# A change to a kernel

A Trainium2 kernel in Tile. Each change is traced through the code before it is run; then its result is given, and at the end why.

## The inputs

From the reference program:

~~~python
D_MODEL = 1024
BATCH = 1
SEQ = 512
DEPTH = 1
DEC_BATCH = 8
DEC_SEQ = 4
PAST_LEN = 1024
PAGE_SIZE = 128
D_CONV = D_MODEL
CONV_W = 3
N_HEADS = 16
HEAD_DIM = 64
N_KV = 4
GROUP = N_HEADS // N_KV
CMP_BLOCK = 32
CMP_STRIDE = 16
SEL_BLOCK = 64
N_SEL = 16
WINDOW = 512
D_PHI = 2 * HEAD_DIM
Q_BLOCK = 128
D_FF = ((8 * D_MODEL // 3 + 255) // 256) * 256
KV_W = N_KV * HEAD_DIM
IN_SIZES = (D_CONV, D_CONV, D_CONV, N_HEADS * HEAD_DIM, KV_W, KV_W, KV_W, KV_W, KV_W, KV_W, 3 * N_HEADS, 2 * D_MODEL)
IN_COLS = 3 * D_CONV + N_HEADS * HEAD_DIM + 6 * KV_W + 3 * N_HEADS + 2 * D_MODEL
EPS = 1e-6
NEG = -1e30
FORCE_BONUS = 1e3
kernel_name = 'hybrid_shortconv_nsa_alibi_adaln_step'
~~~

The reference program's inputs, by name, type and shape:

~~~text
x_prompt: float32 [1, 512, 1024]
x_sample: float32 [8, 4, 1024]
c_prompt: float32 [1, 1024]
c_sample: float32 [8, 1024]
cache_cmp: float32 [1, 80, 128, 2, 4, 64]
cache_sel: float32 [1, 80, 128, 2, 4, 64]
cache_win: float32 [1, 8, 512, 2, 4, 64]
state_conv: float32 [1, 8, 2, 1024]
page_table: int32 [8, 8]
w_ada: float32 [1, 1024, 6144]
b_ada: float32 [1, 6144]
norm1: float32 [1, 1024]
w_in: float32 [1, 1024, 7728]
w_conv: float32 [1, 3, 1024]
b_conv: float32 [1, 1024]
w_out_conv: float32 [1, 1024, 1024]
pe_cmp: float32 [1, 2, 32, 64]
w_phi1: float32 [1, 2, 2048, 128]
w_phi2: float32 [1, 2, 128, 64]
w_o_nsa: float32 [1, 1024, 1024]
w_out: float32 [1, 1024, 1024]
norm2: float32 [1, 1024]
w_gate: float32 [1, 1024, 2816]
w_up: float32 [1, 1024, 2816]
w_down: float32 [1, 2816, 1024]
norm_f: float32 [1024]
~~~

## The kernel

This version passes the check below. Parts that the changes do not touch are left out, as marked.

~~~python
from contextlib import ExitStack
from types import SimpleNamespace
import numpy as np
import concourse.bass as bass
import concourse.tile as tile
from concourse import mybir
from concourse.masks import make_identity
F32 = mybir.dt.float32
F32R = mybir.dt.float32r
I32 = mybir.dt.int32
AF = mybir.ActivationFunctionType
ALU = mybir.AluOpType
AX = mybir.AxisListType
PSUM = bass.MemoryType.PSUM
DRAM = bass.MemoryType.DRAM
D = 1024
KC = 8
TP = 512
TS = 32
NT = TP + TS
# ... lines 21 to 25 left out
N_PHYS = 80
NG = 4
R = 4
DH = 64
FF = 2816
FC = FF // 128
NEG = -1e30
EPS = 1e-6
# ... lines 34 to 39 stand in the diff
C_MERGE = 5680
SLOPES = [2.0 ** (-8.0 * (h + 1) / 16) for h in range(16)]
def _tables():
    p = np.arange(128)
    f = np.float32
    x = np.arange(512)
    d = (x[None, :] - 384) - p[:, None]
    dist = np.where(d <= 0, d, NEG)
# ... lines 48 to 50 left out
    cv = (16 * c + 31 <= q) & (c <= 30)
    cd = np.where(cv, -(q - 16.0 * c - 15.5), NEG).reshape(128, 128)
# ... lines 53 to 62 left out
    b2, gp, g2, r, t = p // 64, p // 32 % 2, p // 16 % 2, p // 4 % 4, p % 4
# ... lines 64 to 73 left out
    bp = np.arange(4)[None, :, None]
    kb = (np.arange(32) // 4)[None, None, :]
    ks = (np.arange(32) % 4)[None, None, :]
    ok = (kb == 2 * bp + b2[:, None, None]) & (ks <= t[:, None, None])
    tnew = np.where(ok, -sl[:, :, None] * (t[:, None, None] - ks), NEG).reshape(128, 128)
    idx = np.broadcast_to(np.arange(16), (128, 16))
    rsum = (b2[:, None] == b2) & (head[:, None] // 4 == head // 4) & (t[:, None] == t)
# ... lines 81 to 85 left out
def _slabs():
    r = np.arange(1024).reshape(8, 128)
    d = {}
    def add(key, src, rows, c0, n):
        d[key] = (src, rows, np.arange(c0, c0 + n))
    for v in range(2):
        d["phi", v] = ("w_phi1", np.arange(2048).reshape(16, 128) + 2048 * v, np.arange(128))
    for s in range(24):
        add(("ada", s), "w_ada", r, s * 256, 256)
    for ty in range(3):
        for v in range(2):
            add(("kv", ty, v), "w_in", r, C_KV + ty * 512 + v * 256, 256)
    add(("gate",), "w_in", r, C_GATE, 128)
    def quarters(key, src, cols):
        d[key] = (src, np.concatenate([r, r]), np.concatenate([np.tile(c, (8, 1)) for c in cols]))
    for gp in range(2):
        for rp in range(2):
# ... lines 103 to 109 stand in the diff
        add(("oc", k2), "w_out_conv", r, k2 * 256, 256)
        p = np.arange(128)
        j = np.arange(8)
        rows = (2 * (j[:, None] // 4) + p[None, :] // 64) * 256 + (j[:, None] % 4) * 64 + p[None, :] % 64
        add(("o", k2), "w_o_nsa", rows, k2 * 256, 256)
        add(("out", k2), "w_out", r, k2 * 256, 256)
        for ph, (c0, n) in enumerate(PHASES):
            add(("dn", ph, k2), "w_down", np.arange(c0 * 128, (c0 + n) * 128).reshape(n, 128), k2 * 256, 256)
    for c2 in range(FC // 2):
        for n, w in (("fg", "w_gate"), ("fu", "w_up")):
            if c2 == 0:
                add((n, c2), w, r, 0, 256)
# ... lines 122 to 124 left out
SLABS = _slabs()
SLAB_AT = {k: i for i, k in enumerate(SLABS)}
# ... lines 127 to 131 left out
def build(tc, a, o):
    nc = tc.nc
    sync, act, dve, pool, pe = nc.sync, nc.scalar, nc.vector, nc.gpsimd, nc.tensor
    top = ExitStack()
    def mkpool(stack, name, space=None, side="left"):
        if space is DRAM:
            return stack.enter_context(tc.tile_pool(name=name, bufs=1, space=DRAM))
        if space is PSUM:
            return stack.enter_context(tc.tile_pool(name=name, bufs=1, space=PSUM))
        return stack.enter_context(tc.tile_pool(name=name, bufs=1, side=side, reuse_waits="tile"))
    cst = mkpool(top, "cst")
    wpool = mkpool(top, "wpool")
    ps = mkpool(top, "ps", space=PSUM)
    dr = mkpool(top, "dr", space=DRAM)
    def lin_ps(nm):
        return ps.tile([128, 512], F32, tag="g", bufs=5, name=nm)
    def tp_ps(nm):
        return ps.tile([128, 512], F32, tag="g", bufs=5, name=nm)
    def s_ps(nm):
        return ps.tile([128, 512], F32, tag="sc", bufs=2, name=nm)
    def acc_ps(nm):
        return ps.tile([128, 512], F32, tag="acc", bufs=1, name=nm)
    uid = [0]
    def nm(s):
        uid[0] += 1
        return f"{s}_{uid[0]}"
    alt = [0]
    def evac(out, in_):
        alt[0] ^= 1
        if alt[0]:
            act.activation(out, in_, AF.Copy)
# ... lines 163 to 177 left out
        return wpool.tile([128, 2048], F32, tag="raw", bufs=3, name=nm(n))
# ... lines 179 to 190 left out
    def slab(*key):
        nk, ncol = len(SLABS[key][1]), SLABS[key][2].shape[-1]
        v = raw_tile("raw")[:, 0:nk * ncol]
        last_slab[0] = queue(lambda: sync.dma_start(v, a["wt"][SLAB_AT[key], :, 0:nk * ncol]))
        return v.rearrange("p (k f) -> p k f", k=nk)
    def split(view, nk=8, perm=None):
        wh = wpool.tile([128, 8, 128], F32R, tag="wh", bufs=2, name=nm("wh"))
# ... lines 198 to 201 left out
        act.activation(oh, view, AF.Copy)
# ... lines 203 to 208 left out
    def linear(w, x, ev):
        wh, wl = w
        xh, xl = x
        for hf in range(2):
            p = lin_ps(nm("lin"))[:, 0:HW[hf]]
            for k in range(KC):
                mm3(p, wh, wl, xh[:, k, hcols(hf)], xl[:, k, hcols(hf)], k, k == 0, k == KC - 1)
            ev(hf, p)
    def linear_gen(w, x, ev):
        wh, wl = w
        xh, xl = x
        for hf in range(2):
            p = lin_ps(nm("lin"))[:, 0:HW[hf]]
            for k in range(KC):
                mm3(p, wh, wl, xh[:, k, hcols(hf)], xl[:, k, hcols(hf)], k, k == 0, k == KC - 1)
                if k == KC - 1:
                    ev(hf, p)
                if k % 4 == 3:
                    yield
    Q = (slice(0, WH), slice(WH, NT))
    kq = (slice(0, 4), slice(4, 8))
    def blocks(x, k, q):
        return tuple(x[n][:, kq[k], Q[q]] for n in range(2))
    def seven(o_, ww, wlp, wsp, behind=None, dma_behind=None):
        wi, ns, late = [0], [0], [iter(())]
        hooks = iter(o_.splits)
# ... lines 235 to 251 left out
        def wslab(*key, summed=0):
            raw = slab(*key)
            y, z = (wsp.tile([128, 8, 128], F32, tag="ws", bufs=3, name=nm("ws")) for _ in range(2))
            if summed:
                src = lambda i: a["wt"][SLAB_AT[key], :, 512 * i:512 * i + 512]
# ... lines 257 to 262 left out
        def prepare(slabs):
            raw, y, z, _ = slabs
# ... lines 265 to 272 left out
        def wpair(slabs, out, ready=None):
# ... lines 274 to 308 left out
            def rest():
                product(pA, W3, 0, o_.T4, False)
                out(1, 0, pA, None)
                yield
                product(pC, WZ, 4, o_.B22, False)
                out(0, 1, pC, s2)
                yield
            late[0] = rest()
            yield
        return SimpleNamespace(wsplit=wsplit, wslab=wslab, wpair=wpair, late=late, prepare=prepare)
    def hcols(hf):
        return slice(*HS[hf])
    def to_hilo(src, hi, lo):
        act.activation(hi, src, AF.Copy)
        return dve.tensor_sub(lo, src, hi.bitcast(F32))
    n1T, n2T, nfT = vec[:, 0:8], vec[:, 8:16], vec[:, 16:24]
    badaT, bconvT = vec[:, 24:72], vec[:, 72:80]
    wconvT = vec[:, 80:104].rearrange("p (k c) -> p k c", k=3)
# ... lines 327 to 329 left out
    def mod_slab(s, v=None):
# ... lines 331 to 337 left out
        act.activation(m4, p[:, 0:128], AF.Copy)
        if modp:
            modp.pop()()
        modp.append(lambda: mod_fin(s, m4))
    modp = []
    def mod_fin(s, m4):
# ... lines 344 to 346 left out
        dst = modT[:, 2 * s:2 * s + 2, :]
        bb = badaT[:, 2 * s:2 * s + 2].rearrange("p (h x) -> p h x", x=1).broadcast_to([128, 2, 9])
        dve.tensor_add(dst, qv[:, 0, :, 0:9], bb)
        dve.tensor_add(dst, qv[:, 1, :, 0:9], dst)
    def tcol(j):
        return slice(TS + j * 128, TS + j * 128 + 128) if j < 4 else slice(0, TS)
# ... lines 353 to 355 left out
    def inv_from_sums(sums, hf, tp_):
# ... lines 357 to 361 left out
        if isinstance(sums, list):
            parts = [(t, w_, c, c + 1) for t, (c, _, w_) in zip(sums, half_toks(hf))]
        for t, w_, a0, a1 in parts:
            dve.tensor_scalar(m[0:w_, a0:a1], t[0:w_, a0:a1], 1.0 / D, EPS, ALU.mult, ALU.add)
# ... lines 366 to 368 left out
        dve.scalar_tensor_tensor(y, u, 1.5, y, ALU.add, ALU.mult)
        return y
    def square_acc(x, k, hf, acc, tp_, first, bufs=2):
        if first:
            act.activation(acc, x[:, k, hcols(hf)], AF.Square)
        else:
            sq = tp_.tile([128, 288], F32, tag="sq", bufs=bufs, name=nm("sq"))[:, 0:HW[hf]]
            return act.activation(sq, x[:, k, hcols(hf)], AF.Square), dve.tensor_add(acc, acc, sq)
    def tok_sums(acc, hf, acc2=None):
# ... lines 378 to 384 left out
    def inv_bcast(iv, hf, tp_, dg=None, inv=None):
# ... lines 386 to 393 left out
        act.activation(inv, p, AF.Copy)
        return inv
    last_mod = [None]
    def modulate(x, inv, A, sh, hi, lo, hf, tp_, full=None):
        c0 = TS if hf == 0 else 288
        cs = slice(c0, c0 + 256)
        for k in range(KC):
            u = tp_.tile([128, 256], F32, tag="md_u", bufs=2, name=nm("md_u"))
            dve.scalar_tensor_tensor(u, x[:, k, cs], A[:, k, 0:1], inv[:, HW[hf] - 256:HW[hf]], ALU.mult, ALU.mult)
            if full is None:
                act.activation(hi[:, k, cs], u, AF.Identity, bias=sh[:, k, 0:1])
                dve.scalar_tensor_tensor(lo[:, k, cs], u, sh[:, k, 0:1], hi[:, k, cs].bitcast(F32), ALU.add, ALU.subtract)
            else:
                act.activation(full[:, k, cs], u, AF.Identity, bias=sh[:, k, 0:1])
                last_mod[0] = to_hilo(full[:, k, cs], hi[:, k, cs], lo[:, k, cs])
            if hf == 0 and k == 0:
                t = tp_.tile([128, KC, TS], F32, tag="md_s", bufs=1, name=nm("md_s")) if full is None else full[:, :, 0:TS]
                t4 = t.rearrange("p k (b t) -> p k b t", t=4)
                bc = lambda z: z[:, :, 1:9].rearrange("p k (b x) -> p k b x", x=1).broadcast_to([128, KC, 8, 4])
                dve.tensor_mul(t, x[:, :, 0:TS], inv[:, 0:TS].rearrange("p (x n) -> p x n", x=1).broadcast_to([128, KC, TS]))
                dve.tensor_mul(t4, t4, bc(A))
                dve.tensor_add(t4, t4, bc(sh))
                to_hilo(t, hi[:, :, 0:TS], lo[:, :, 0:TS])
            yield
# ... lines 418 to 424 left out
    base = mkpool(top, "base")
    def xbig(n):
        return base.tile([128, KC, NT], F32, tag="xbig", name=n)
    mid = ExitStack()
    mp = mkpool(mid, "mid")
    smid = ExitStack()
    sp = mkpool(smid, "smid", side="right")
    kcs = [sp.tile([128, 2, 2, 63], F32, name=f"kcs{bp}") for bp in range(4)]
    vext = sp.tile([128, 8, 256], F32, name="vext")
    gT = sp.tile([128, NT], F32, name="gT")
    qbd = sp.tile([128, 8, 2, 32], F32, name="qbd")
    kn = sp.tile([128, 2, 2, 32], F32, name="kn")
    gtok = mp.tile([128, 4, 48], F32, name="gtok")
    kcd = mp.tile([128, 4, 32], F32, name="kcd")
    vcp = mp.tile([128, 256], F32, name="vcp")
# ... lines 440 to 445 stand in the diff
    ptr = mp.tile([1, 64], I32, name="ptr")
    ptv = a["page_table"].rearrange("(x b) g -> x (b g)", x=1)
    queue(lambda: sync.dma_start(ptr, ptv))
    p0 = ExitStack()
    wphip = mkpool(p0, "wphi", side="right")
    wph = [wphip.tile([128, 16, 128], F32R, name=f"wph{j}") for j in range(2)]
    wpl = [wphip.tile([128, 16, 128], F32R, name=f"wpl{j}") for j in range(2)]
    hp = wphip.tile([128, HP_W], F32, name="hp")
# ... lines 454 to 457 left out
    def phi_load(v, hc=None):
        if hc is None:
            rws.append(slab("phi", v))
            return
        if hc == 0:
            rws.append(raw_tile("raw").rearrange("p (k f) -> p k f", k=16))
        part = lambda z: z.rearrange("p (s c) f -> p s (c f)", s=2)[:, :, hc * 512:hc * 512 + 512]
        queue(lambda: sync.dma_start(part(rws[v]), part(a["wt"][SLAB_AT[("phi", v)]].rearrange("p (k f) -> p k f", k=16))))
    def phi_split(v, qt):
        qs = slice(4 * qt, 4 * qt + 4)
        act.activation(wph[v][:, qs], rws[v][:, qs], AF.Copy)
# ... lines 469 to 481 left out
    gst = ExitStack()
    gat = mkpool(gst, "gat", side="right")
    gb_ = {}
    WHY = "a page table names pages of the cache"
    def pages_of(b, cache, dst, cs=slice(0, 512), pgs=range(8), eng=None):
        src = a[cache].rearrange("(n p) w -> n p w", p=128)
# ... lines 488 to 491 left out
        for pg, r in zip(pgs, regs):
            in_order(lambda: eng.dma_start(dst(pg), src[bass.ds(r, 1)].rearrange("n p w -> (n p) w")[:, cs]))
    def cmp_gather(b):
        if b == 6:
            ts = [raw_tile("gt6").rearrange("p (j w) -> p j w", j=4) for _ in range(2)]
        elif b in (2, 5, 7):
            ts = [gat.tile([128, 8, 512], F32, tag="gt", bufs=1, name=nm("gt"))]
        else:
            ts = [hpool.tile([128, KC * NT], F32, tag="h" + "hl"[b in (1, 4)], bufs=1, name=nm("gt"))[:, 0:4096].rearrange("p (j w) -> p j w", j=8)]
# ... lines 501 to 503 left out
    xst = ExitStack()
    xp = mkpool(xst, "xp", side="right")
# ... lines 506 to 508 left out
    for pgs, eng in ((range(5), None), (range(5, 8), act)):
        pages_of(0, "cache_cmp", lambda pg: gb_[0][0][:, pg, 0:256], slice(0, 256), pgs, eng)
# ... lines 511 to 514 left out
    pages_of(0, "cache_cmp", lambda pg: gb_[0][0][:, pg, 256:512], slice(256, 512))
# ... lines 516 to 520 left out
    def cmp_split(b, v, hc):
        c0 = v * 256 + hc * 128
        hi = wpool.tile([128, 8, 128], F32R, tag=("wh", "wl")[hc], bufs=2, name=nm("xh"))
        lo = gat.tile([128, 8, 128], F32R, tag="xl", bufs=4, name=nm("xl"))
        n = 8 // len(gb_[b])
        for q, t in enumerate(gb_[b]):
            raw, js = t[:, :, c0:c0 + 128], slice(n * q, n * q + n)
            last_hi[0] = act.activation(hi[:, js], raw, AF.Copy)
            last_lo[0] = dve.tensor_sub(lo[:, js], raw, hi[:, js].bitcast(F32))
        return hi, lo
    def cmp_M(v, xs_, po, early=False):
# ... lines 532 to 541 left out
        for n_, (_, _, s, w, m) in enumerate(ops):
            pe.matmul(po[:, s * 256:s * 256 + 256], lhsT=w, rhs=m, start=(n_ == 0), stop=(n_ == len(ops) - 1))
    def cmp_finish(b, v, po):
        bp, b2 = b // 2, b % 2
        pv = po.rearrange("p (s j g c) -> p s g j c", s=2, j=8, g=4)
        t1 = wphip.tile([128, 4, 8, 8], F32, tag="t1", bufs=2, name=nm("t1"))
        act.activation(t1, pv[:, 0], AF.Identity, bias=pbias[:, v:v + 1])
        dve.tensor_add(t1[:, :, :, 0:7], t1[:, :, :, 0:7], pv[:, 1, :, :, 1:8])
        dve.tensor_add(t1[:, :, 0:7, 7], t1[:, :, 0:7, 7], pv[:, 1, :, 1:8, 0])
        h1 = wphip.tile([128, 4, 63], F32, tag="h1", bufs=2, name=nm("h1"))
        act.activation(h1, t1.rearrange("p g j c -> p g (j c)")[:, :, 0:63], AF.Gelu_apprx_tanh)
        return lambda: cmp_out2(bp, b2, v, h1)
    def cmp_out2(bp, b2, v, h1):
        p = tp_ps(nm("ph2"))
        if v == 0:
# ... lines 557 to 559 left out
            evac(kcs[bp][:, :, b2, :], p[:, 0:126].rearrange("p (a c) -> p a c", a=2))
        else:
            for g in range(4):
                pe.matmul(p[0:63, g * 64:(g + 1) * 64], lhsT=h1[:, g, :], rhs=w2[:, 1, :], start=True, stop=True)
            evac(vext[0:63, 2 * bp + b2, :], p[0:63, 0:256])
# ... lines 565 to 569 left out
    dve.tensor_reduce(sel, ident.rearrange("p (a b) -> p b a", b=32)[:, 0, :], axis=AX.X, op=ALU.add)
# ... lines 571 to 627 left out
        for _ in range(3 if n < 15 else 4):
# ... lines 629 to 633 left out
    def kv_type(ty, rp, x32=None, between=()):
        between = iter(between)
        for v in range(2):
            sl = slab("kv", ty, v)
            stage = rp.tile([128, 4, 256], F32, tag="stage", bufs=1, name=nm("stage")) if v and ty else None
            for gp in range(2):
                dst = rp.tile([128, NT], F32, tag="kvT", bufs=3, name=nm("kvT"))
# ... lines 641 to 647 left out
    def kv_post(ty, v, gp, dst, stage, rp, x32):
# ... lines 649 to 655 left out
        if v == 0:
            hl = [rp.tile([128, TP], F32R, tag=f"q{n}", bufs=2, name=nm("k" + n)) for n in "hl"]
            to_hilo(dst[:, TS:NT], *hl)
            for n in range(2):
                sync.dma_start(k_dr[gp][n][:, (ty - 1) * TP:ty * TP], hl[n].bitcast(F32))
            dve.tensor_copy(kn[:, gp, ty - 1, :], dst[:, 0:TS])
            return
        p = tp_ps(nm("kvt"))
        for i in range(4):
            pe.transpose(p[:, i * 128:(i + 1) * 128], dst[:, tcol(i)], ident)
# ... lines 666 to 668 left out
        pe.transpose(sps[ty][0:32, gp * 128:gp * 128 + 128], dst[:, 0:TS], ident)
# ... lines 670 to 672 left out
        rows = rp.tile([32, 256], F32, tag="rows", bufs=1, name=nm("rows"))
        evac(rows, sps[ty][0:32, 0:256])
        q0 = 64 + 32 * (ty - 1)
        act.activation(vext[q0:q0 + 32], rows.rearrange("p (x f) -> p x f", x=1).broadcast_to([32, 8, 256]), AF.Copy)
    def cmp_prompt(v, x32, rp):
# ... lines 678 to 691 left out
        act.activation(h1[:, :, 0:31], ph.rearrange("p (g c) -> p g c", g=4)[:, :, 0:31], AF.Gelu_apprx_tanh, bias=pbias[:, v:v + 1])
        kvp.append(lambda: cmp_out(v, h1, rp))
    def cmp_out(v, h1, rp):
        p = tp_ps(nm("pph2"))
        if v == 0:
# ... lines 697 to 699 left out
            for gg in range(2):
                me, ot = slice(gg * 64, gg * 64 + 64), slice(64 - gg * 64, 128 - gg * 64)
# ... lines 702 to 709 left out
    rst = ExitStack()
    rp = mkpool(rst, "rp", side="right")
# ... lines 712 to 716 left out
    while kvp:
        kvp.pop(0)()
    rst.close()
    p0.close()
    t7st = ExitStack()
    t7p = mkpool(t7st, "t7p", side="right")
    T_ = [tuple(t7p.tile([128, 4, WH], F32R, name=f"S{i}_{n}") for n in ("hi", "lo")) for i in (1, 2, 3, 4)]
    rst = ExitStack()
    rp = mkpool(rst, "rp2", side="right")
    fq = lambda k, q: xT[:, kq[k], Q[q]]
    t0, t1 = (rp.tile([128, 4, WH], F32, tag="st", bufs=2, name=f"st{i}") for i in range(2))
    q7st = ExitStack()
    o7 = SimpleNamespace(snap_ops=[], splits=())
    h7 = seven(o7, *(mkpool(q7st, n) for n in ("ww7", "wlp7", "wsp7")))
    first = []
    def sum_12():
        dve.tensor_sub(t0, fq(0, 0), fq(0, 1))
        dve.scalar_tensor_tensor(t1, t0, -1.0, fq(1, 1), ALU.mult, ALU.subtract)
        to_hilo(t1, *T_[1])
    def sum_34():
        to_hilo(t0, *T_[0])
        first.append(h7.wslab("q", 0, 0))
        dve.scalar_tensor_tensor(t1, t1, -1.0, fq(1, 0), ALU.mult, ALU.subtract)
        t2 = rp.tile([128, 4, WH], F32, tag="st", bufs=2, name="st2")
        dve.tensor_sub(t2, fq(1, 1), fq(0, 1))
        first.append(t2)
    kv_type(2, rp, between=(sum_12, sum_34, lambda: to_hilo(first[1], *T_[2]), lambda: to_hilo(t1, *T_[3])))
    sl = slab("gate")
    wg = h7.wsplit(sl, False)
    ready = h7.prepare(first[0])
    linear(wg, h, lambda hf, p: act.activation(gT[0:48, hcols(hf)], p[0:48, :], AF.Sigmoid))
    while kvp:
        kvp.pop(0)()
# ... lines 750 to 760 left out
    rqst = ExitStack()
    rq = mkpool(rqst, "rq", side="right")
    pool.memset(qbd, 0.0)
    def pair_out(G, done):
        def out(m, q, p, s_):
            g_ = G[:, m, Q[q]]
            if m == 0:
                dve.tensor_add(g_, p, s_)
            elif s_ is not None:
                dve.scalar_tensor_tensor(g_, p, -1.0, s_, ALU.mult, ALU.subtract)
            else:
                act.activation(g_, p, AF.Copy, scale=-1.0)
            if q != m:
                done(m, G[:, m, :])
        return out
    def q_done(gp, rp_):
        def done(r2, g_):
            r = rp_ * 2 + r2
            ch = gp * 4 + r
            hi, lo = (rq.tile([128, TP], F32R, tag=f"q{n}", bufs=2, name=nm("q" + n)) for n in "hl")
            act.activation(hi, g_[:, TS:NT], AF.Copy, scale=qsc[:, ch:ch + 1])
            dve.scalar_tensor_tensor(lo, g_[:, TS:NT], qsc[:, ch:ch + 1], hi.bitcast(F32), ALU.mult, ALU.subtract)
            for gg in range(2):
                pr = slice(gg * 64, gg * 64 + 64)
                dve.tensor_scalar_mul(qbd[pr, :, gp, gg * 16 + r * 4:gg * 16 + r * 4 + 4], g_[pr, 0:TS].rearrange("p (b t) -> p b t", t=4), 0.125)
            for n, t in enumerate((hi, lo)):
                sync.dma_start(q_dr[gp][n][:, r * TP:(r + 1) * TP], t.bitcast(F32))
# ... lines 788 to 799 stand in the diff
        next(wp)
        next(h7.late[0], None)
        next(wp)
    for _ in h7.late[0]:
        pass
    rqst.close()
    q7st.close()
# ... lines 807 to 817 stand in the diff
            conv_w[nme, k // 2] = slab(nme, k // 2)
        return conv_w[nme, k // 2]
# ... lines 820 to 826 stand in the diff
    pool.dma_start(tb, a["tab_b"])
    off = 0
    tbs = []
    for w_ in (1024, 512, 64, 128, 16, 128, 128, 4):
        tbs.append(tb[:, off:off + w_])
        off += w_
    t_sel, t_win, t_cmp, t_new, t_idx, t_rs, t_gs, t_gb = tbs
# ... lines 834 to 884 stand in the diff
        xs_ = s_ps(nm("sx"))
        for b2, gp, rows in quads:
# ... lines 887 to 894 stand in the diff
        softmax_part(sx[:, 96:128], xs_[:, 96:128], t_new[:, bp * 32:bp * 32 + 32], n5[:, 2:3])
        sm = small(6, "sm")
        pool.memset(px[:, 63:64], 0.0)
        act.activation(px[:, 0:63], sx[:, 0:63], AF.Exp, scale=-1.0, bias=n5[:, 0:1], accum_out=sm[:, 0:1])
# ... lines 899 to 905 stand in the diff
        G = small(3, "G")
        dve.tensor_copy(G, ip[:, 64:67])
        imp = small(16, "imp")
        iv = ip[:, 0:64].rearrange("p (s c) -> p s c", c=4)
        dve.tensor_reduce(imp, iv, axis=AX.X, op=ALU.add)
        dve.tensor_add(imp[:, 1:16], iv[:, 0:15, 3], imp[:, 1:16])
        mn = small(2, "mn")
        dve.tensor_reduce(mn[:, 0:1], imp[:, 1:15], axis=AX.X, op=ALU.min)
        eqv = small(14, "eqv")
        dve.scalar_tensor_tensor(eqv, imp[:, 1:15], mn[:, 0:1], t_idx[:, 1:15], ALU.is_equal, ALU.mult)
        dve.tensor_reduce(mn[:, 1:2], eqv, axis=AX.X, op=ALU.max)
        mk = small(16, "mk")
        dve.tensor_scalar(mk, t_idx, mn[:, 1:2], NEG, ALU.is_equal, ALU.mult)
        bs = smp.tile([128, 1024], F32, tag="bs", bufs=1, name=nm("bs"))
        for jh in range(2):
            pool.tensor_tensor(bs[:, jh * 512:(jh + 1) * 512].rearrange("p (s k) -> p s k", s=8),
# ... lines 922 to 930 stand in the diff
            for q4 in range(k):
                p = s_ps(nm("ss"))
                for b2, gp, rows in quads:
                    pe.matmul(p[rows, :], lhsT=qbd[:, b0 + b2, gp, :], rhs=keys(b2, gp, q4), start=True, stop=True)
                softmax_part(S[:, q4 * 512:(q4 + 1) * 512], p, tables[q4], nx[:, q4:q4 + 1])
            dve.tensor_copy(nx[:, k:k + 1], n5[:, br:br + 1])
            m1 = small(1, "m1")
            dve.tensor_reduce(m1, nx[:, 0:k + 1], axis=AX.X, op=ALU.min)
            ex = small(2, "ex")
            act.activation(S[:, 0:nj * 128], S[:, 0:nj * 128], AF.Exp, scale=-1.0, bias=m1, accum_out=ex[:, 0:1])
            act.activation(px[:, xo:xo + 32], sx[:, xo:xo + 32], AF.Exp, scale=-1.0, bias=m1, accum_out=ex[:, 1:2])
            f1 = small(1, "f1")
            dve.tensor_add(f1, ex[:, 0:1], ex[:, 1:2])
            dve.reciprocal(f1, f1)
# ... lines 945 to 983 stand in the diff
            for gg in range(2):
                pr = slice(gg * 64, gg * 64 + 64)
                src = tp[pr, b2 * 64:b2 * 64 + 64].rearrange("p (a g x) -> p a g x", a=2, g=2)[:, :, gg, :].rearrange("p a (r t) -> p a r t", t=4)
                c0 = (b0 + b2) * 4
                dve.tensor_copy(o_s[pr, :, c0:c0 + 4].rearrange("p (a r) t -> p a r t", a=2), src)
    def ncv_out():
        nco = cv.tile([18, 2, 512], F32, name="nco")
        for half in range(2):
            p = tp_ps(nm("ncp"))
            for k in range(4):
                pe.transpose(p[0:18, k * 128:(k + 1) * 128], ncv[:, half * 4 + k, :], ident)
            dve.tensor_copy(nco[:, half, :], p[0:18, :])
# ... lines 996 to 1021 stand in the diff
    op_ = mkpool(ost, "ost", side="right")
    oT = op_.tile([128, KC, TP], F32, name="oT")
    C = yinf
    pst = ExitStack()
    at1 = mkpool(pst, "at1", side="right")
    qs_ = [at1.tile([128, 4, TP], F32R, name=f"qs{j}") for j in range(2)]
    vtok = [at1.tile([128, 4, 256], F32, name=f"vtok{br}") for br in range(2)]
# ... lines 1029 to 1033 left out
    def k_stack(g):
        gp, me = g // 2, slice((g % 2) * 64, (g % 2) * 64 + 64)
# ... lines 1036 to 1040 left out
    def q_stack(g):
        gp, me = g // 2, slice((g % 2) * 64, (g % 2) * 64 + 64)
# ... lines 1043 to 1048 left out
    for br in range(2):
        vload = sync.dma_start(vtok[br].rearrange("p i f -> p (i f)"), v_dr[br])
    with tc.issue_after(vload.ins):
        mods_ahead = [slab("ada", 8), slab("ada", 9)]
    yst = ExitStack()
    y3p = mkpool(yst, "y3p", side="right")
    yh, yl = (y3p.tile([128, KC, NT], F32R, name="yin_" + n_) for n_ in ("hi", "lo"))
    at2st = ExitStack()
    at = mkpool(at2st, "at2", side="right")
    pc0 = at.tile([128, 4, 4, 32], F32, name="pc0")
    def oc_gen():
        for k2 in range(4):
            so = slab("oc", k2) if k2 else oc_slabs[0]
            for kk in range(2):
                k = k2 * 2 + kk
                wh, wl = split(so[:, :, kk * 128:(kk + 1) * 128])
                for hf in range(2):
                    t = ga_next.pop(0) if ga_next else ga_tile(hf)
                    sync.dma_start(t, ga_dr[k][:, hcols(hf)])
                    p = lin_ps(nm("lin"))[:, 0:HW[hf]]
                    for kc in range(KC):
                        mm3(p, wh, wl, yh[:, kc, hcols(hf)], yl[:, kc, hcols(hf)], kc, kc == 0, kc == KC - 1)
                    dve.tensor_mul(C[:, k, hcols(hf)], p, t)
                    yield
    pcnt, p_ops, e_ops = [0], [], []
    def pev(out, in_):
        pcnt[0] += 1
        if pcnt[0] % 6:
            act.activation(out, in_, AF.Copy)
        else:
            dve.tensor_copy(out, in_)
    def cmp_probs(g, qs):
# ... lines 1081 to 1084 left out
        act.activation(ct, p, AF.Copy)
# ... lines 1086 to 1099 left out
        dve.tensor_reduce(sm, v3, axis=AX.X, op=ALU.add)
# ... lines 1101 to 1103 left out
        pool.tensor_tensor(v3, v3, bc(sm), op=ALU.mult)
        return pc
    def unit(g, i, ks, qs, pc, beside=lambda r: None):
        n = 128 * (i + 1)
        gp, gg = g // 2, g % 2
# ... lines 1109 to 1111 left out
        for r in range(4):
# ... lines 1113 to 1121 left out
            else:
                sps = []
                for br in range(2):
                    sp = (s_ps if br else lin_ps)(nm("sp"))
                    pe.matmul(sp[:, 0:n], lhsT=ql, rhs=kh[:, br, 0:n], start=True, stop=False)
                    pe.matmul(sp[:, 0:n], lhsT=ql, rhs=kl[:, br, 0:n], start=False, stop=True)
                    sps.append(sp[:, 0:n])
            for br in range(2):
                c = br * 4 + r
                t = oT[:, br * 4 + r, :] if g == 0 and i == 3 else atp.tile([128, 512 if i % 2 else 384], F32, tag="PX" if i % 2 else "PY", bufs=8, name=nm("P"))
                p_ops.append(dve.tensor_tensor_reduce(out=t[:, 0:n], in0=sps[br], in1=t_dist[:, 512 - n:512], scale=-hs, scalar=3e38, op0=ALU.add, op1=ALU.min, accum_out=nms[:, c:c + 1]))
                e_ops.append(act.activation(t[:, 0:n], t[:, 0:n], AF.Exp, scale=-1.0, bias=nms[:, c:c + 1], accum_out=sums[:, c:c + 1]))
                P[br, r] = t
# ... lines 1135 to 1138 left out
        for br in range(2):
            for r in range(4):
                c = br * 4 + r
                dve.tensor_scalar_mul(P[br, r][:, 0:n], P[br, r][:, 0:n], fac[:, c:c + 1])
        yield
# ... lines 1144 to 1147 left out
        act.activation(pct, tp[:, 0:128], AF.Copy)
        def pv_pair(j, pts_):
            for br in range(2):
                pe.matmul(acc[br * 64:br * 64 + 64, :], lhsT=vtok[br][:, j, g * 64:(g + 1) * 64], rhs=pts_[br], start=(j == 0), stop=False)
        for j in range(i + 1):
            pts_ = []
# ... lines 1154 to 1177 left out
    for _ in fill:
# ... lines 1179 to 1183 left out
    ga_tile = lambda hf: at2.tile([128, 288], F32, tag="ga", bufs=2, name=nm("ga"))[:, 0:HW[hf]]
# ... lines 1185 to 1213 left out
    for _ in ocf:
# ... lines 1215 to 1237 left out
    for k2 in range(4):
        sy = slab("o", k2)
        for kk in range(2):
            k = k2 * 2 + kk
            cs = slice(kk * 128, kk * 128 + 128)
            gb = op5.tile([128, NT], F32, tag="gb", bufs=2, name=nm("gb"))
# ... lines 1244 to 1282 left out
        for _ in modulate(x1, inv_bcast(iv, hf, n2), A2, sh2, h2[0], h2[1], hf, n2, h2f):
            pass
        yield
    for k2 in range(4):
# ... lines 1287 to 1336 left out
        act.activation(t2, fq(0, 1), AF.Copy, scale=-1.0)
# ... lines 1338 to 1354 left out
    for c in range(2):
# ... lines 1356 to 1361 left out
        early.append((c, wx.tile([128, NT], F32, name=nm("ffg")), w))
    for hf in range(2):
        for c, g_, w in early[::1 - 2 * hf]:
# ... lines 1365 to 1384 left out
    def gate_out(G):
        def out(m, q, p, s_):
            g_ = G[:, m, Q[q]]
# ... lines 1388 to 1425 left out
        for _ in late[0]:
            pass
    def win_shift(b, h_):
        if b not in range(DEC_B):
            return
        rows = lambda z: z.rearrange("(n t) w -> n (t w)", t=4)
        src, dst = rows(a["cache_win"][b, 4:512, :]), rows(o["new_win_sample"][b])
        with tc.issue_after(last_slab[0].ins):
            sync.dma_start(dst[h_::2], src[h_::2])
    for c2 in range(1, FC // 2):
        G = Gs[c2 % 2]
# ... lines 1437 to 1443 left out
        up = wpair(wslab("fu", c2, summed=int(c2 == 1)), up_out(G, 2 * c2))
# ... lines 1445 to 1468 left out
    def down_post(m, hf, pl):
        last = m == KC - 1
# ... lines 1471 to 1514 left out
    for m, hf, ks in jobs:
# ... lines 1516 to 1519 left out
        if (m, hf) not in pls:
# ... lines 1521 to 1557 left out
def _arrays(inputs):
    arrs = {k: np.ascontiguousarray(np.asarray(inputs[k])).reshape(s) for k, s in _SHAPES.items()}
    w = {k: np.asarray(inputs[k]).reshape(s) for k, s in _WEIGHTS.items()}
    wt = np.zeros((len(SLABS), 128, 2048), np.float32)
    for i, (src, rows, cols) in enumerate(SLABS.values()):
# ... lines 1563 to 1594 left out
~~~

## The check

Each version is built for the chip and then run in the instruction-level simulator with its race detector on. The run must end, and the outputs must be finite and agree with the reference within bounds. A version can fail by a data race, a semaphore race, a deadlock, NaN or inf, wrong values, a read of memory that it has not written, or a refusal by the build. The simulator fills memory that was never written with NaN and refuses most reads of bytes that still belong to an earlier tile. Tile gives a tile its slot at its first write; tiles of one tag take their slots in the order in which the code first writes them, while other ready work may be reordered; a deadlock over slots is found when the kernel is built.

## Change 1, to the kernel above

~~~diff
--- before.py
+++ after.py
@@ -34,6 +34,7 @@
 PHASES = ((0, 8), (8, 8), (16, 6))
 WH = 272
 GB7 = 3
+CV7 = 2
 C_BG, C_CG, C_XIN, C_Q = 0, 1024, 2048, 3072
 C_KV = 4096
 C_GATE = 5632
@@ -103,7 +104,7 @@
             quarters(("q", gp, rp), "w_in", [np.concatenate([np.arange(64) + C_Q + (2 * gp + gg) * 256 + (2 * rp + r2) * 64 for gg in range(2)]) for r2 in range(2)])
     for k2 in range(4):
         for n, c in (("cg", C_CG), ("xin", C_XIN), ("bg", C_BG), ("ga", C_MERGE), ("gb", C_MERGE + 1024)):
-            if n == "ga" or (n == "gb" and k2 < GB7):
+            if n == "ga" or (n == "gb" and k2 < GB7) or (n in ("cg", "xin", "bg") and k2 >= CV7):
                 quarters((n, k2), "w_in", [c + k2 * 256 + m * 128 + np.arange(128) for m in range(2)])
             else:
                 add((n, k2), "w_in", r, c + k2 * 256, 256)
@@ -440,6 +441,7 @@
     hst = ExitStack()
     hpool = mkpool(hst, "hpool")
     gb_dr, ga_dr = ([dr.tile([128, NT], F32, name=f"{n}_dr{c}") for c in range(8)] for n in ("gb", "ga"))
+    conv_dr = {n: {k: dr.tile([128, NT], F32, name=f"{n}_dr{k}") for k in range(2 * CV7, KC)} for n in ("cg", "xin", "bg")}
     q_dr = [[dr.tile([128, 4 * TP], F32, name=f"q_dr{c}{n}") for n in "hl"] for c in range(2)]
     k_dr = [[dr.tile([128, 2 * TP], F32, name=f"k_dr{c}{n}") for n in "hl"] for c in range(2)]
     v_dr = [dr.tile([128, 1024], F32, name=f"v_dr{j}") for j in range(2)]
@@ -788,12 +790,15 @@
         return done
     def gb_done(k2):
         return lambda m, g_: sync.dma_start(gb_dr[2 * k2 + m], g_)
+    def conv_done(n, k2):
+        return lambda m, g_: sync.dma_start(conv_dr[n][2 * k2 + m], g_)
     def ga_done(k2):
         def done(m, g_):
             act.activation(g_, g_, AF.Sigmoid)
             sync.dma_start(ga_dr[2 * k2 + m], g_)
         return done
     pairs = [(("q", gp, rp_), q_done(gp, rp_)) for gp in range(2) for rp_ in range(2)]
+    pairs += [((n, k2), conv_done(n, k2)) for k2 in range(CV7, 4) for n in ("cg", "xin", "bg")]
     pairs += [(("gb", k2), gb_done(k2)) for k2 in range(GB7)] + [(("ga", k2), ga_done(k2)) for k2 in range(4)]
     for n, (key, done) in enumerate(pairs):
         wp = h7.wpair(h7.wslab(*key) if n else first[0], pair_out(G7[n % 3], done), None if n else ready)
@@ -807,11 +812,15 @@
     t7st.close()
     cst2 = ExitStack()
     srp = mkpool(cst2, "srp", side="right")
-    rows_of = {}
+    rows_of, win_of = {}, {}
     def gather(bp):
         rows_of[bp] = [srp.tile([128, 8, 512], F32, tag="sraw", bufs=3, name=nm("sraw")) for _ in range(2)]
         for b2 in range(2):
             pages_of(2 * bp + b2, "cache_sel", lambda pg: rows_of[bp][b2][:, pg, :])
+    def win_rows(bp):
+        win_of[bp] = wt = srp.tile([128, 2, 2048], F32, tag="sraw", bufs=3, name=nm("wraw"))
+        for b2 in range(2):
+            sync.dma_start(wt[:, b2], a["cache_winT"][2 * bp + b2])
     conv_w = {}
     def slab_for(nme, k):
         if (nme, k // 2) not in conv_w:
@@ -820,7 +829,10 @@
     for nme in ("cg", "xin", "bg"):
         slab_for(nme, 0)
     gather(0)
+    win_rows(0)
     yinf = xbig("yinf")
+    gast = ExitStack()
+    gap_ = mkpool(gast, "gap")
     cv = mkpool(cst2, "cv", side="right")
     smp = mkpool(cst2, "smp", side="right")
     tb = smp.tile([128, TB_W], F32, name="tb")
@@ -834,51 +846,67 @@
     stT = cv.tile([128, 8, 16], F32, name="stT")
     sync.dma_start(stT.rearrange("p k n -> p (k n)"), a["state_conv"])
     ncv = cv.tile([128, 8, 18], F32, name="ncv")
-    def conv_gen(k):
-        cg = cv.tile([128, NT], F32, tag="cg", bufs=1, name=nm("cg"))
-        yield from conv_lin("cg", k, lambda hf, p: act.activation(cg[:, hcols(hf)], p, AF.Copy))
+    def conv_u(k):
         up = cv.tile([128, 562], F32, tag="up", bufs=1, name=nm("up"))
         us = up[:, 514:562].rearrange("p (b t) -> p b t", t=6)
         pool.memset(up[:, 0:2], 0.0)
         pool.tensor_copy(us[:, :, 0:2], stT[:, k, :].rearrange("p (b t) -> p b t", t=2))
-        def ev_x(hf, p):
-            if hf == 0:
-                dve.tensor_mul(us[:, :, 2:6], p[:, 0:TS].rearrange("p (b t) -> p b t", t=4), cg[:, 0:TS].rearrange("p (b t) -> p b t", t=4))
-                dve.tensor_mul(up[:, 2:258], p[:, TS:288], cg[:, TS:288])
-            else:
-                dve.tensor_mul(up[:, 258:514], p, cg[:, 288:NT])
-        yield from conv_lin("xin", k, ev_x)
+        return up, us
+    def conv_v(k, up, us):
         v = cv.tile([128, 560], F32, tag="v", bufs=1, name=nm("v"))
         act.activation(v, up[:, 0:560], AF.Identity, scale=wconvT[:, 0, k:k + 1], bias=bconvT[:, k:k + 1])
         dve.scalar_tensor_tensor(v, up[:, 1:561], wconvT[:, 1, k:k + 1], v, ALU.mult, ALU.add)
         dve.scalar_tensor_tensor(v, up[:, 2:562], wconvT[:, 2, k:k + 1], v, ALU.mult, ALU.add)
         pool.tensor_copy(ncv[:, k, 0:2], up[:, 512:514])
         pool.tensor_copy(ncv[:, k, 2:18].rearrange("p (b t) -> p b t", t=2), us[:, :, 4:6])
+        return v
+    by_t = lambda z: z.rearrange("p (b t) -> p b t", t=4)
+    v_s = lambda v: v[:, 512:560].rearrange("p (b t) -> p b t", t=6)[:, :, 2:6]
+    def conv_gen(k):
+        cg = cv.tile([128, NT], F32, tag="cg", bufs=1, name=nm("cg"))
+        yield from conv_lin("cg", k, lambda hf, p: act.activation(cg[:, hcols(hf)], p, AF.Copy))
+        up, us = conv_u(k)
+        def ev_x(hf, p):
+            if hf == 0:
+                dve.tensor_mul(us[:, :, 2:6], by_t(p[:, 0:TS]), by_t(cg[:, 0:TS]))
+                dve.tensor_mul(up[:, 2:258], p[:, TS:288], cg[:, TS:288])
+            else:
+                dve.tensor_mul(up[:, 258:514], p, cg[:, 288:NT])
+        yield from conv_lin("xin", k, ev_x)
+        v = conv_v(k, up, us)
         def ev_b(hf, p):
             if hf == 0:
-                pv = p[:, 0:TS].rearrange("p (b t) -> p b t", t=4)
-                vv = v[:, 512:560].rearrange("p (b t) -> p b t", t=6)[:, :, 2:6]
-                dve.tensor_mul(yinf[:, k, 0:TS].rearrange("p (b t) -> p b t", t=4), pv, vv)
+                dve.tensor_mul(by_t(yinf[:, k, 0:TS]), by_t(p[:, 0:TS]), v_s(v))
                 dve.tensor_mul(yinf[:, k, TS:288], p[:, TS:288], v[:, 0:256])
             else:
                 dve.tensor_mul(yinf[:, k, 288:NT], p, v[:, 256:512])
         yield from conv_lin("bg", k, ev_b)
+    loaded = {}
+    def conv_load(k):
+        cg, x = loaded[k] = [gap_.tile([128, NT], F32, tag="gb", bufs=2, name=nm("cl")) for _ in range(2)]
+        for n, dst in (("cg", cg), ("xin", x), ("bg", yinf[:, k, :])):
+            sync.dma_start(dst, conv_dr[n][k])
+    def conv_loaded(k):
+        cg, x = loaded[k]
+        up, us = conv_u(k)
+        dve.tensor_mul(us[:, :, 2:6], by_t(x[:, 0:TS]), by_t(cg[:, 0:TS]))
+        dve.tensor_mul(up[:, 2:514], x[:, TS:NT], cg[:, TS:NT])
+        v = conv_v(k, up, us)
+        dve.tensor_mul(by_t(yinf[:, k, 0:TS]), by_t(yinf[:, k, 0:TS]), v_s(v))
+        dve.tensor_mul(yinf[:, k, TS:NT], yinf[:, k, TS:NT], v[:, 0:512])
     def conv_lin(n, k, ev):
         w = split(slab_for(n, k)[:, :, (k % 2) * 128:(k % 2) * 128 + 128])
-        if k % 2 and k < 7:
+        if k % 2 and k + 1 < 2 * CV7:
             slab_for(n, k + 1)
         yield from linear_gen(w, h, ev)
     def softmax_part(out, pin, table, nmx):
         dve.tensor_tensor_reduce(out=out, in0=pin, in1=table, scale=-1.0, scalar=3e38, op0=ALU.add, op1=ALU.min, accum_out=nmx)
     def small(w_, n):
         return smp.tile([128, w_], F32, tag=f"sm_{n}", bufs=2, name=nm(n))
-    def sample_gen(bp):
-        b0 = 2 * bp
-        sraw = rows_of.pop(bp)
-        wt = srp.tile([128, 2, 2048], F32, tag="sraw", bufs=3, name=nm("wraw"))
-        for b2 in range(2):
-            sync.dma_start(wt[:, b2], a["cache_winT"][b0 + b2])
-        quads = [(b2, gp, slice(b2 * 64 + gp * 32, b2 * 64 + gp * 32 + 32)) for b2 in range(2) for gp in range(2)]
+    QUADS = [(b2, gp, slice(b2 * 64 + gp * 32, b2 * 64 + gp * 32 + 32)) for b2 in range(2) for gp in range(2)]
+    cmp_of = {}
+    def cmp_gen(bp):
+        b0, quads = 2 * bp, QUADS
         gm = smp.tile([48, 128], F32, tag="gm", bufs=1, name=nm("gm"))
         gsrc = gT[0:48, bp * 8:bp * 8 + 8].rearrange("p (b x t) -> p b x t", b=2, x=1).broadcast_to([48, 2, 16, 4])
         dve.tensor_mul(gm.rearrange("p (b x t) -> p b x t", b=2, x=16), t_gs[0:48].rearrange("p (b x t) -> p b x t", b=2, x=16), gsrc)
@@ -887,8 +915,8 @@
             pe.matmul(xs_[rows, 0:63], lhsT=qbd[:, b0 + b2, gp, :], rhs=kcs[bp][:, gp, b2, :], start=True, stop=True)
         for b2, gp, rows in quads:
             pe.matmul(xs_[rows, 64:128], lhsT=qbd[:, b0 + b2, gp, :], rhs=kn[:, gp].rearrange("p x n -> p (x n)"), start=True, stop=True)
-        sx = smp.tile([128, 128], F32, tag="sx", bufs=1, name=nm("sxs"))
-        px = smp.tile([128, 128], F32, tag="px", bufs=1, name=nm("px"))
+        sx = smp.tile([128, 128], F32, tag="sx", bufs=2, name=nm("sxs"))
+        px = smp.tile([128, 128], F32, tag="px", bufs=2, name=nm("px"))
         n5 = small(5, "n5")
         softmax_part(sx[:, 0:63], xs_[:, 0:63], t_cmp[:, 0:63], n5[:, 0:1])
         softmax_part(sx[:, 64:96], xs_[:, 64:96], t_new[:, bp * 32:bp * 32 + 32], n5[:, 1:2])
@@ -899,7 +927,7 @@
         rc = small(1, "rc")
         dve.reciprocal(rc, sm[:, 0:1])
         dve.tensor_scalar_mul(px[:, 0:63], px[:, 0:63], rc)
-        yield 4
+        yield
         ip = tp_ps(nm("imp"))
         pe.matmul(ip[:, 0:64], lhsT=t_rs, rhs=px[:, 0:64], start=True, stop=True)
         pe.matmul(ip[:, 64:67], lhsT=gm, rhs=t_gb[0:48, 0:3], start=True, stop=True)
@@ -922,9 +950,15 @@
                                t_sel[:, jh * 512:(jh + 1) * 512].rearrange("p (s k) -> p s k", s=8),
                                mk[:, jh * 8:jh * 8 + 8].rearrange("p (s y) -> p s y", y=1).broadcast_to([128, 8, 64]), op=ALU.add)
         dve.tensor_scalar_mul(px[:, 0:63], px[:, 0:63], G[:, 0:1])
-        yield 3
+        cmp_of[bp] = sx, px, n5, G, bs
+        yield
+    def rows_gen(bp):
+        b0, quads = 2 * bp, QUADS
+        sraw = rows_of.pop(bp)
+        wt = win_of.pop(bp)
+        sx, px, n5, G, bs = cmp_of.pop(bp)
         acc = acc_ps(nm("sacc"))
-        def branch(keys, vals, nj, tables, xo, br, first, wait):
+        def scores(keys, nj, tables, xo, br):
             S = smp.tile([128, 1024], F32, tag="S", bufs=1, name=nm("S"))
             nx = small(4, "nx")
             k = nj // 4
@@ -945,39 +979,50 @@
             dve.tensor_mul(f1, f1, G[:, br:br + 1])
             dve.tensor_scalar_mul(S[:, 0:nj * 128], S[:, 0:nj * 128], f1)
             dve.tensor_scalar_mul(px[:, xo:xo + 32], px[:, xo:xo + 32], f1)
-            yield wait
+            return S
+        def turned(S, nj):
             pts_ = []
-            for q4 in range(k):
+            for q4 in range(nj // 4):
                 tp = tp_ps(nm("pt"))
                 for j in range(4):
                     pe.transpose(tp[:, j * 128:(j + 1) * 128], S[:, (q4 * 4 + j) * 128:(q4 * 4 + j + 1) * 128], ident)
                 pt_ = smp.tile([128, 512], F32, tag="pts", bufs=2, name=nm("pts"))
                 evac(pt_, tp)
                 pts_.append(pt_)
-            yield 2
+            return pts_
+        def values(pts_, vals, nj, first):
             for j in range(nj):
                 for b2, gp, rows in quads:
                     pe.matmul(acc[rows, 0:128], lhsT=pts_[j // 4][:, (j % 4) * 128 + rows.start:(j % 4) * 128 + rows.stop],
                               rhs=vals(b2, gp, j), start=(first and j == 0), stop=False)
-        yield from branch(lambda b2, gp, q4: sraw[b2][:, 4 * q4:4 * q4 + 4, gp * 128:(gp + 1) * 128],
-                          lambda b2, gp, j: sraw[b2][:, j, 256 + gp * 128:384 + gp * 128],
-                          8, [bs[:, 0:512], bs[:, 512:1024]], 64, 1, True, 5)
-        yield 1
+        S = scores(lambda b2, gp, q4: sraw[b2][:, 4 * q4:4 * q4 + 4, gp * 128:(gp + 1) * 128], 8, [bs[:, 0:512], bs[:, 512:1024]], 64, 1)
+        yield
+        pts_ = turned(S, 8)
+        yield
+        values(pts_, lambda b2, gp, j: sraw[b2][:, j, 256 + gp * 128:384 + gp * 128], 8, True)
+        conv_load(2 * CV7 + bp)
         if bp < 3:
             gather(bp + 1)
-        yield from branch(lambda b2, gp, q4: wt[:, b2, gp * 512:(gp + 1) * 512],
-                          lambda b2, gp, j: wt[:, b2, 1024 + j * 256 + gp * 128:1152 + j * 256 + gp * 128],
-                          4, [t_win], 96, 2, False, 4)
+        S = scores(lambda b2, gp, q4: wt[:, b2, gp * 512:(gp + 1) * 512], 4, [t_win], 96, 2)
+        if bp == 3:
+            conv_loaded(7)
+        yield
+        pts_ = turned(S, 4)
+        yield
+        values(pts_, lambda b2, gp, j: wt[:, b2, 1024 + j * 256 + gp * 128:1152 + j * 256 + gp * 128], 4, False)
         tp = tp_ps(nm("ptx"))
         pe.transpose(tp[:, 0:128], px, ident)
         ptx = smp.tile([128, 128], F32, tag="ptx", bufs=1, name=nm("ptx"))
         dve.tensor_copy(ptx, tp[:, 0:128])
-        yield 1
+        if bp < 3:
+            win_rows(bp + 1)
+            conv_loaded(4 + bp)
+        yield
         for b2, gp, rows in quads:
             pe.matmul(acc[rows, 0:128], lhsT=ptx[:, rows], rhs=vext[:, b0 + b2, gp * 128:gp * 128 + 128], start=False, stop=True)
         ob = smp.tile([128, 128], F32, tag="ob", bufs=1, name=nm("ob"))
         act.activation(ob, acc[:, 0:128], AF.Copy)
-        yield 2
+        yield
         tp = tp_ps(nm("ot"))
         pe.transpose(tp[:, 0:128], ob, ident)
         for b2 in range(2):
@@ -996,26 +1041,46 @@
         nco = nco.rearrange("p h f -> p (h f)")
         pool.dma_start(o["new_conv_prompt"], nco[0:2, :])
         pool.dma_start(o["new_conv_sample"], nco[2:18, :])
-    gast = ExitStack()
-    gap_ = mkpool(gast, "gap")
     def gb_gen(sg):
         for kk in range(2):
             g_ = gap_.tile([128, NT], F32, tag="gb", bufs=2, name=nm("gb"))
             yield from linear_gen(split(sg[:, :, kk * 128:(kk + 1) * 128]), h, lambda hf, p: act.activation(g_[:, hcols(hf)], p, AF.Copy))
             pool.dma_start(gb_dr[2 * GB7 + kk], g_)
     def fill_gen():
-        for k in range(KC):
+        for k in range(2 * CV7):
             yield from conv_gen(k)
         ncv_out()
         yield from gb_gen(slab("gb", GB7))
     fill = fill_gen()
-    for _ in range(6):
-        next(fill)
-    steps = [[4, 3, 5, 2, 1, 4, 2, 1, 2]] * 3 + [[4, 3, 5, 2, 1, 4, 1, 1, 1]]
+    def filler(n):
+        for _ in range(n):
+            next(fill)
+    filler(3)
+    cmps = cmp_gen(0)
+    next(cmps)
+    filler(3)
+    next(cmps)
+    filler(4)
+    last = iter(())
     for bp in range(4):
-        for _, n in zip(sample_gen(bp), steps[bp]):
-            for _ in range(n):
-                next(fill)
+        rows = rows_gen(bp)
+        cmps = cmp_gen(bp + 1) if bp < 3 else iter(())
+        next(rows)
+        next(last, None)
+        filler(4)
+        next(rows)
+        next(cmps, None)
+        filler(1)
+        next(rows)
+        filler(3)
+        next(rows)
+        next(cmps, None)
+        filler(1)
+        next(rows)
+        filler(1)
+        next(rows)
+        last = rows
+    next(last, None)
     cst2.close()
     smid.close()
     ost = ExitStack()
~~~

### Trace

1. The diff, in order.
 - `CV7 = 2` is a new constant.
 - `_slabs`: cg, xin and bg with `k2 >= 2` become `quarters` slabs.
 - `conv_dr`: DRAM tiles for channels 4..7 of cg, xin and bg.
 - `conv_done` and six new `pairs` entries produce those channels.
 - `win_rows(bp)`: the window load, tag "sraw" (bufs=3), leaves the old `sample_gen`.
 - `gap_` opens earlier, with the same tag "gb" and bufs=2.
 - `conv_gen` is split into `conv_u` (tag "up", bufs=1), `conv_v` (tag "v", bufs=1) and evacuations.
 - `conv_load` and `conv_loaded` handle channels 4..7.
 - `conv_lin` prefetches only while `k + 1 < 2 * CV7`.
 - `cmp_gen` and `rows_gen` replace `sample_gen`; "sx" and "px" get bufs=2.
 - `fill_gen` covers k = 0..3, and a new driver loop uses `filler(n)`.

2. Slabs. `add` gives nk=8 and ncol=256. `quarters` gives 16 row groups and 16 column rows of 128, so nk=16 and ncol=128. Both fill 2048 columns. `conv_lin` slices `[:, :, (k % 2) * 128:...]` only from slabs of k = 0..3, which stay in the `add` form. At k=1 the test 2 < 4 loads slab 1; at k=3 the test 4 < 4 is false. No quarters slab is read in the wrong layout.

3. `conv_dr`. Does each channel get written under the name that is read? `conv_done(n, k2)` writes index `2 * k2 + m`: 4, 5, 6, 7. The dict covers `range(4, 8)`. `conv_load(2 * CV7 + bp)` reads 4..7. The writes come from `pairs`, before any load, and these are pool tiles whose dependencies are tracked. The DMAs go on the sync queue; the Trainium skill (DMA page) says a shared queue does not order a read after a write and that the completion semaphore does, and the tracked tile dependency supplies that wait. Closed.

4. Arithmetic of `conv_loaded`. `up[:, 2:514]` takes `x[:, 32:544]`, 512 wide; `us[:, :, 2:6]` takes the 32 sample columns; the `memset` and `pool.tensor_copy` fill the rest of the 562. `v[:, 0:512]` multiplies 512 prompt columns, and `v_s` is the old `vv` view. All operands are SBUF fp32 on VectorE, ScalarE or GpSimd, so GpSimd touches no PSUM. The formulas are those of `conv_gen`.

5. "sraw", 3 slots: `gather(0)` takes two and `win_rows(0)` the third. `gather(1)` is issued in the third `next(rows)`, after `values(...)` has read both row tiles. `win_rows(1)` is issued in the fifth, after the window `values`. First writes therefore follow the releases in code order.

6. Compressed tiles. `cmp_gen(1)` writes sx, px and n5 while `rows_gen(0)` still uses its own; each has two slots. `bs` has one slot, last read in the first `next(rows)`, and its successor is written in the second `next(cmps)`, after the fourth. `acc` of bp+1 is first written in its third step, after `next(last, None)` has finished the previous step 7, and `ob` has copied the old `acc` earlier still.

7. Fill count. `linear_gen` yields at k=3 and k=7 for each of two halves: 4. One `conv_gen` is 12, four are 48, `gb_gen` adds 8: 56. The driver takes 3+3+4=10, then 4+1+3+1+1=10 per bp: 50. No StopIteration; the rest is left for `for _ in fill`. `ncv_out` runs at call 49, after the fourth `next(rows)` of bp=3 (calls 41-44, 45, 46-48, 49). `conv_loaded(7)` sits in the third, so every `ncv` channel is written by then.

8. Tag "gb": `conv_load(4)` takes both slots and `conv_loaded(4)` reads both before `conv_load(5)`. After channel 7 come the two `g_` tiles of `gb_gen`. These are in order.

9. Tags "up" and "v" have one slot each and two interleaved users. Where is `conv_gen` when `conv_loaded` is called? Within one `conv_gen`, calls 1-4 do cg; call 5 runs `conv_u`, whose `pool.memset(up[:, 0:2], 0.0)` is the first write of "up", and starts xin; calls 6 and 8 evacuate the two halves through `ev_x`; call 9 runs `conv_v`, which first writes "v" and is the last reader of "up"; calls 10 and 12 read "v" in `ev_b`. So after calls 5 to 8 (mod 12) "up" is held and its "v" is not yet written.

10. Calls before each `conv_loaded`.
 - Channel 4 (bp=0, fifth `next(rows)`): 10+4+1+3+1 = 19 = 12+7.
 - Channel 5: 29 = 24+5.
 - Channel 6: 39 = 36+3.
 - Channel 7 (bp=3, third `next(rows)`): 40+4+1 = 45 = 36+9.
 
 At 45, `conv_gen(3)` has already written its "v", so channel 7 only waits for `ev_b`. At 39 nothing is held. At 19 and 29 "up" is held.

11. The case at 19, with code order as printed: up(1) was written at call 17. Then `conv_loaded(4)` writes up(4) and v(4). Then call 20 writes `up[:, 258:514]` of up(1), and call 21 runs `conv_v(1)`, which reads up(1) and writes v(1).
 - up(4) needs the single "up" slot, so it waits for all accesses of up(1), the last of them in `conv_v(1)`.
 - `conv_v(1)` starts with `act.activation(v, up[:, 0:560], ...)`, which writes v(1), so it needs the single "v" slot.
 - In code order v(4) is first written before v(1), so v(1) waits for v(4) to be placed and released.
 - v(4) is written by the activation that reads up(4), which waits for up(1).

12. Can reordering open this ring? Other ready work may move, so `ev_x` of call 20 can run ahead of the blocked memset. But first writes of one tag keep code order, so v(1) cannot overtake v(4), and nothing else releases up(1): its remaining reader is exactly the blocked `conv_v(1)`. The ring is up(4) → up(1) → v(1) → v(4) → up(4). The old code had one user in strict sequence, up(k) then v(k), so no such ring could form. Call 29 repeats the pattern with up(2), up(5), v(5) and v(2).

13. Remaining places: sx and px grow by 1 KiB per partition, and the total cannot be formed from the printed lines. `gap_` opens earlier on the left, after `hpool`, with the same size. Neither supports a finding.

14. Weighing: slabs, DRAM staging, gathers and the compressed tiles hold. The crossed order on the one-slot tags "up" and "v" at call 19 does not depend on timing, and a slot deadlock is found while the kernel is built, ahead of any simulated value. The forecast is a deadlock over slots.

Verdict before the run: it deadlocks (chance of passing: 7 in 100).

### Result

The version deadlocked.

~~~text
DeadlockException: Deadlock detected!
Tile up_667_5713 (needed by I-5714, InstMemset from kernel.py::852) is waiting for a slot of tag 'up' of pool 'cv' (bufs=1); all of that tag's slots are held by up_649_5615.
Tile cl_700_5930 (needed by I-5932, InstDMACopy from kernel.py::888) is waiting for a slot of tag 'gb' of pool 'gap' (bufs=2); all of that tag's slots are held by cl_639_5525, cl_640_5526.
Tile wh_796_6577 (needed by I-6579, InstActivation from kernel.py::203) is waiting for a slot of tag 'wh' of pool 'wpool' (bufs=2); all of that tag's slots are held by wh_741_6213, wh_767_6417.
Tile sraw_758_6331 (needed by I-6350, InstDMACopy from kernel.py::495) is waiting for a slot of tag 'sraw' of pool 'srp' (bufs=3); all of that tag's slots are held by sraw_702_5935, sraw_703_5936, wraw_726_6112.
Tile pt_744_6244 (needed by I-6245, InstMatmult from kernel.py::988) is waiting for a slot of tag 'g' of pool 'ps' (bufs=5); all of that tag's slots are held by lin_683_5790, lin_684_5817, lin_723_6079, lin_739_6181, lin_743_6217.
Tile S_760_6383 (needed by I-6390, InstCustomDveAnt from kernel.py::903) is waiting for a slot of tag 'S' of pool 'smp' (bufs=1); all of that tag's slots are held by S_731_6149.
Tile raw_832_6889 (needed by I-6890, InstDMACopy from kernel.py::195) is waiting for a slot of tag 'raw' of pool 'wpool' (bufs=3); all of that tag's slots are held by raw_652_5622, raw_682_5788, raw_823_6803.
If the tiles on a line above must be live at the same time, raise bufs= for their tag or give some of them another tag.
  line 1656, in kernel: with tile.TileContext(nc) as tc:
~~~

## Trying a fix

Step 12 found this ring. In the message, up_667, waiting at the memset of conv_u, is channel 4's tile, and up_649, the holder, is that of conv_gen(1), written at call 17. The waiting cl_700 and the held cl_639 and cl_640 follow from the blocked conv_loaded(4).

~~~diff
--- before.py
+++ after.py
@@ -1005,8 +1005,10 @@
             gather(bp + 1)
         S = scores(lambda b2, gp, q4: wt[:, b2, gp * 512:(gp + 1) * 512], 4, [t_win], 96, 2)
-        if bp == 3:
-            conv_loaded(7)
+        if bp == 0:
+            conv_loaded(4)
         yield
         pts_ = turned(S, 4)
+        if bp:
+            conv_loaded(4 + bp)
         yield
         values(pts_, lambda b2, gp, j: wt[:, b2, 1024 + j * 256 + gp * 128:1152 + j * 256 + gp * 128], 4, False)
@@ -1017,5 +1019,4 @@
         if bp < 3:
             win_rows(bp + 1)
-            conv_loaded(4 + bp)
         yield
         for b2, gp, rows in quads:
~~~

The loaded channels now come after calls 15, 28, 38 and 48, at remainders 3, 4, 2 and 0 of 12. No conv_gen then holds "up" or "v", so both tags are used in strict sequence. Each follows its own conv_load and precedes the next; channel 7 precedes ncv_out at call 49. No space is added. The risk is a fault hidden behind the deadlock, so passing is likely but not certain. Chance of passing: 77 in 100.

The patched version passed the check.

The run confirms that with `conv_loaded` after calls 15, 28, 38 and 48 the slots can be ordered and the outputs agree; the patched version was not run on a chip. The patch cures the fault for the check. Channel 4 gives up the four fill calls between its `conv_load` and its use. No hunk was tested alone. The placement rests on the fill counts and was run only with these; if they change, the calls have to be counted again. No other printed place needs mending.

## Why change 1 failed

The rule is that first writes of one tag keep code order, each waiting for a free slot; it comes from the stated check. Before the change `conv_gen` was the only user of "up" and "v", and each channel finished with both before the next one began. The patched version restores that strict sequence between the two users by where the calls stand.

On a chip. The build stops while the instructions are being ordered, so no program exists and nothing reaches a chip.

The trace in hindsight. Steps 9 to 12 decided it: the 12-call cycle, the count 19 = 12+7, and the ring. The recount of 10+4+1+3+1 holds, as do 29, 39 and 45, and the fill total of 56 against 50 calls. The result settles the question of step 12, whether reordering could open the ring: it could not. Step 12's "Call 29 repeats the pattern" was not run as a separate ring. Step 13 left the space total unformed; the patched version adds no tile and passes, so the tiles of the change fit. That pass also bears out the arithmetic of step 4. Step 7's ordering of `ncv_out` still holds there, with `conv_loaded(7)` in the fourth `next(rows)`, after call 48 and before call 49.

To carry over. When a second code path starts to use tags of a generator that is stepped between its calls, count the steps at each call and see which slots the generator then holds. A ring forms where the second path waits for a held slot, the generator gives that slot up only after it has first-written another shared tag, and the second path's tile of that other tag comes earlier in the code, cannot be written before the second path gets the held slot, and has to be released before the generator's tile can take its slot.
